# A change to a kernel

A Trainium2 kernel in Tile. Each change is traced through the code before it is run; then its result is given, and at the end why.

## The inputs

From the reference program:

~~~python
D_MODEL = 1024
BATCH = 1
SEQ = 256
DEPTH = 1
ATT_Q_HEADS = 8
ATT_KV_HEADS = 2
ATT_HEAD_DIM = 64
WINDOW = 128
ATT_BLOCK = 128
GLA_HEADS = 4
GLA_DK = 64
GLA_DV = 128
GLA_GATE_RANK = 16
GLA_GATE_NORMALIZER = 16.0
GLA_CHUNK = 64
N_EXPERTS = 32
TOP_K = 4
D_EXPERT = 1024
SWIGLU_LIMIT = 7.0
SWIGLU_ALPHA = 1.702
MOE_BLOCK = 128
NORM_EPS = 1e-6
ATT_WIDTH = ATT_Q_HEADS * ATT_HEAD_DIM
ATT_KV_WIDTH = ATT_KV_HEADS * ATT_HEAD_DIM
GLA_K_WIDTH = GLA_HEADS * GLA_DK
GLA_V_WIDTH = GLA_HEADS * GLA_DV
MIX_WIDTH = ATT_WIDTH + GLA_V_WIDTH
IN_SPLITS = (ATT_WIDTH, ATT_KV_WIDTH, ATT_KV_WIDTH, GLA_K_WIDTH, GLA_K_WIDTH, GLA_V_WIDTH, GLA_V_WIDTH, GLA_GATE_RANK)
IN_WIDTH = 2 * ATT_WIDTH + 2 * ATT_KV_WIDTH + 2 * GLA_K_WIDTH + 2 * GLA_V_WIDTH + GLA_GATE_RANK - ATT_WIDTH
HEAD_DIM = 64
NSA_HEADS = 4
NSA_W = NSA_HEADS * HEAD_DIM
NSA_CMP_LEN = 32
NSA_CMP_STRIDE = 16
NSA_CMP_HIDDEN = 256
NSA_SEL_BLOCK = 64
NSA_TOPN = 16
NSA_WINDOW = 512
MOBA_HEADS = 4
BIG = 1e9
def setup_inputs(seed=0):
    out = dict(first_inputs(seed))
    for name, value in second_inputs(seed + 1).items():
        if name != "x":
            out[name + "_2"] = value
    for name, value in third_inputs(seed + 2).items():
        if name != "x":
            out[name + "_3"] = value
    return out
def setup_inputs(seed=0):
    import zlib
    import numpy as np
    out = dict(_drawn_inputs(seed))
    spreads = {}
    factors = {'g_post_mix': 2.821,
     'g_post_ffn': 5.619,
     'sinks': 3.042,
     'b_mlp1': 4.62,
     'b_mlp2': 5.574,
     'c_3': 8.0,
     'w_ada_3': 8.0,
     'b_ada_3': 8.0,
     'norm1_3': 8.0,
     'norm2_3': 8.0,
     'w_in_3': 8.0,
     'w_ret_o_3': 8.0,
     'q_norm_3': 8.0,
     'kv_norm_3': 8.0,
     'w_uq_3': 8.0,
     'w_ukv_3': 8.0,
     'w_mla_o_3': 8.0,
     'w_out_3': 8.0,
     'w_grp_3': 8.0,
     'b_grp_3': 64.0,
     'w_exp_3': 8.0,
     'b_exp_3': 64.0,
     'w1_3': 8.0,
     'w3_3': 8.0,
     'w2_3': 8.0,
     'final_norm_3': 7.933}
    for name, (base, spread) in spreads.items():
        noise = np.random.default_rng([zlib.crc32(name.encode()), seed]).standard_normal(out[name].shape)
        drawn = base * np.exp(spread * noise) if base else spread * noise
        out[name] = __import__('jax').numpy.asarray(drawn.astype(out[name].dtype))
    for name, factor in factors.items():
        out[name] = (out[name] * factor).astype(out[name].dtype)
    return out
~~~

## The kernel

This version passes the check below. Parts that the changes do not touch are left out, as marked.

~~~python
import itertools
import math
from contextlib import ExitStack, contextmanager
import numpy as np
import concourse.bass as bass
import concourse.tile as tile
from concourse import mybir
F32 = mybir.dt.float32
F32R = mybir.dt.float32r
I32 = mybir.dt.int32
U32 = mybir.dt.uint32
AF = mybir.ActivationFunctionType
# ... lines 13 to 18 left out
P = 128
T = 256
D = 1024
KD = 8
# ... lines 23 to 25 left out
class Kern:
    def __init__(self, ctx, tc, a):
# ... lines 28 to 31 left out
        self.ring.add(ctx.enter_context(tc.tile_pool(name="ring", bufs=RING)), RING)
# ... lines 33 to 36 left out
        self.ada = ctx.enter_context(tc.tile_pool(name="ada", bufs=2))
# ... lines 38 to 48 left out
        self.iota_p = self.cload("iota_p", [P, 1], pool)
        self.iota_32 = self.cload("iota_32", [P, 1], pool)
        self.before = self.cload("before", [P, P], pool)
# ... lines 52 to 55 left out
    def banks(self, **tags):
# ... lines 57 to 77 left out
    def cload(self, name, shape, pool=None, eng=None):
# ... lines 79 to 87 left out
    def bank(self, use="x"):
        return self.ps[use].tile([P, 512], F32, tag="b", name="bank")
# ... lines 90 to 106 left out
    def wraw(self, src):
        if self.early:
            shape, w, _ = self.early.pop(0)
# ... lines 110 to 112 left out
    def wstream(self, src, nk, between=None, eng=None):
        if self.early:
            shape, w, done = self.early.pop(0)
# ... lines 116 to 134 left out
class Cycle:
    def __init__(self):
        self.pools, self.n, self.limit = [], 0, None
    def add(self, pool, bufs, turn=False):
# ... lines 139 to 147 left out
    def next(self):
        self.n += 1
        return self.pools[self.n % (self.limit or len(self.pools))]
# ... lines 151 to 162 left out
    K, N = w.shape
# ... lines 164 to 203 left out
    parts = [p if isinstance(p, tuple) else (1, p) for p in parts]
# ... lines 205 to 210 left out
class Ada:
    def __init__(self, K, c, w, b, pool=None):
        nc = K.nc
        pool = pool or K.const
        self.K, self.w = K, w
# ... lines 216 to 221 left out
    def tile(self, n, pe, wv=None):
        K, nc = self.K, self.K.nc
        wv = (K.wtile(K.a[self.w][n]) if wv is None else wv).rearrange("p (k n) -> p k n", k=KD)
        terms, ps = [], None
        if pe:
            ps = K.bank()[0:1, :256]
            for k in range(pe):
                nc.tensor.matmul(ps, self.c[:, k:k + 1], wv[:, k], start=k == 0, stop=k == pe - 1)
        if pe < KD:
            acc = self.pool.tile([P, 256], F32, tag="acc", name="acc")
            nc.vector.tensor_scalar(acc, wv[:, pe], self.c[:, pe:pe + 1], None, op0=ALU.mult)
            for k in range(pe + 1, KD):
                nc.vector.scalar_tensor_tensor(acc, wv[:, k], self.c[:, k:k + 1], acc, op0=ALU.mult, op1=ALU.add)
            terms.append((acc, K.ones[:, 0:1]))
        return n, terms, ps
# ... lines 237 to 239 left out
        K, nc = self.K, self.K.nc
# ... lines 241 to 246 left out
        ps = K.bank()
# ... lines 248 to 250 left out
        for _ in range(6):
# ... lines 252 to 254 left out
    def part(self, i):
        return self.mod[:, 8 * i:8 * i + 8]
    def tiles(self, ns, pe=lambda n: 0):
# ... lines 258 to 265 left out
    def steps(self, parts, pe=lambda n: 0):
        return self.tiles([4 * i + n for i in parts for n in range(4)], pe)
class Fill:
    def __init__(self, ad, ns):
        self.ad, self.ns, self.next, self.done = ad, ns, 0, 0
        self.w, self.ps, self.acc = [], [], []
# ... lines 272 to 274 left out
        K = self.ad.K
        for _ in range(min(m, KD * len(self.ns) - self.next)):
# ... lines 277 to 281 left out
    def copy(self):
        for i in range(len(self.acc), self.next // KD):
            acc = self.ad.pool.tile([P, 256], F32, tag="acc", name="acc")[0:1]
            self.ad.K.nc.scalar.copy(acc, self.ps[i])
            self.acc.append(acc)
# ... lines 287 to 292 left out
    ps = K.bank()[:, :T]
# ... lines 294 to 296 left out
def fold(K, sq, nk):
# ... lines 298 to 304 left out
    ps = rstd_sum(K, sq, nk)
# ... lines 306 to 309 left out
def mm_fm(K, out, w, j, x, first=True, last=True):
# ... lines 311 to 325 left out
def mm_tm(K, out, w, c, x, t, k0=0, first=True, last=True):
# ... lines 327 to 335 left out
        K.nc.tensor.matmul(out, lhsT(k), rhs(k), start=k == 0, stop=k == KD - 1)
def square_rows(K, pool, x, nk=KD):
    sq = pool.tile([P, nk, T], F32, tag="sq", name="sq")
    for k in range(0, nk, 2):
        K.nc.scalar.activation(out=sq[:, k:k + 2], in_=x[:, k:k + 2], func=AF.Square)
    return sq
def to_split(K, pool, x, shape, tag, step=2):
# ... lines 343 to 350 left out
class Sums:
    def __init__(self, K, pool, keep=None, tag="lat"):
        self.K = K
# ... lines 354 to 357 left out
        self.ps = [self.K.bank("u" if "u" in self.K.ps else "x")[:, 0:1] for _ in range(2)]
# ... lines 359 to 368 left out
    def rstd(self, eps=1e-6):
        K, nc = self.K, self.K.nc
        for t in range(2):
            nc.scalar.activation(out=self.r[:, t:t + 1], in_=self.ps[t], func=AF.Sqrt, scale=1.0 / D, bias=K.eps(eps))
        nc.vector.reciprocal(self.r, self.r)
    def rows(self):
        K = self.K
        ps = K.bank()[:, :T]
# ... lines 377 to 381 left out
    def __init__(self, K, pool, x, scale, shift, r, split=True, keep=False):
        self.K, self.pool, self.x, self.scale, self.shift, self.r, self.split = K, pool, x, scale, shift, r, split
# ... lines 384 to 401 left out
def norm_mod(K, pool, x, scale, shift, eps=1e-6, split=True):
    n = NormMod(K, pool, x, scale, shift, rstd_rows(K, pool, square_rows(K, pool, x), KD, D, eps), split)
# ... lines 404 to 407 left out
def transpose_to(K, out, x, n=P):
    K.nc.tensor.transpose(out, x, K.ident[:n, :n])
def mix1(K, ad, bm, also, then, man):
# ... lines 411 to 413 left out
    with ExitStack() as cs:
        pool = cs.enter_context(tc.tile_pool(name="m1", bufs=1))
        tmp = cs.enter_context(tc.tile_pool(name="m1t", bufs=2))
        with tc.manual_schedule(engines=MANUAL):
            next(mods)
# ... lines 419 to 421 left out
            fold(K, sq, KD)
            next(mods)
            ps = rstd_sum(K, sq, 2)
            next(mods)
            r = pool.tile([P, T], F32, name="rstd")
            nc.scalar.activation(out=r, in_=ps, func=AF.Sqrt, scale=1.0 / D, bias=K.eps(1e-6))
            nc.vector.reciprocal(r, r)
            next(mods)
            next(mods)
            A = K.const.tile([P, KD], F32, name="A1")
            nc.vector.scalar_tensor_tensor(A, ad.part(1), 1.0, g[:, 0:8], op0=ALU.add, op1=ALU.mult)
            norm = NormMod(K, pool, x, A, ad.part(0), r, keep=True)
            for k in range(KD):
                if k % 3 == 0:
                    next(mods)
# ... lines 437 to 452 left out
        b1 = K.const.tile([2 * E1, D], F32, name="b1")
# ... lines 454 to 456 left out
        rp = K.ada.tile([P, T], F32, tag="acc", name="route1_p")[:, :99]
        nc.gpsimd.dma_start(out=rp, in_=a["route1_p"])
# ... lines 459 to 467 left out
        def decays():
# ... lines 469 to 473 left out
            nc.scalar.copy(gaT, ps[:16, :T])
# ... lines 475 to 499 left out
        def attention():
# ... lines 501 to 510 left out
            nc.scalar.copy(akT, ps[:, :T])
# ... lines 512 to 514 left out
            nc.scalar.copy(av, ps[:, :T].rearrange("p (t n) -> p t n", t=2))
# ... lines 516 to 521 left out
            for t in (1, 0):
# ... lines 523 to 528 left out
                for jj in range(2):
                    ps = [K.bank().rearrange("p (j s) -> p j s", j=2) for _ in range(2)]
# ... lines 531 to 573 left out
            atts.append(to_split(K, pool, att, [P, 4, T], "att"))
        def linear():
# ... lines 576 to 588 left out
            for n in range(2):
# ... lines 590 to 593 left out
                nc.scalar.copy(v[:, :, 256 * n:256 * n + 256], ps)
# ... lines 595 to 601 left out
            ps = [K.bank()[:, :256].rearrange("p (q c i) -> p q c i", q=2, c=2) for _ in range(2)]
# ... lines 603 to 617 left out
            for c in range(3):
# ... lines 619 to 624 left out
                st = pool.tile([P, 2, P], F32, tag=("bsum", "up", "gaT")[c], name=f"state{c}")
                for q in range(2):
                    nc.vector.scalar_tensor_tensor(st[:, q], S[c][:, q], ex[2][:, q, 64 * c + 63:64 * c + 64], ps[:, q],
                                                   op0=ALU.mult, op1=ALU.add)
                S.append(st)
# ... lines 630 to 635 left out
            on = pool.tile([P, 2, 4, P], F32, name="on")
            junk = pool.tile([P, P], F32, name="junk")
            inter = [K.bank().rearrange("p (t q n) -> p t q n", t=2, q=2) for _ in range(2)]
# ... lines 639 to 645 left out
            for u in range(2):
                nc.scalar.copy(on[:, :, u::2], inter[u])
# ... lines 648 to 675 left out
            ogs.append(to_split(K, pool, og, [P, 4, T], "h"))
        att = attention()
        next(att)
        next(att)
        decays()
        weave(att, linear(), ad.steps((2, 4)), also)
        yb = [[K.bank() for _ in range(2)] for _ in range(2)]
        def output():
            for half, xs in enumerate((atts[0], ogs[0])):
# ... lines 685 to 693 left out
        nc.vector.scalar_tensor_tensor(A2, ad.part(4), 1.0, g[:, 16:24], op0=ALU.add, op1=ALU.mult)
        res = Residual(K, pool, yb)
        res.gain(ad.part(2), g[:, 8:16])
# ... lines 697 to 716 left out
        fill.copy()
    return x, A2, g, sums, wr, rp, b1, fill
class Residual:
    def __init__(self, K, pool, y, eps=1e-6):
        self.K, self.y, self.eps = K, y, eps
        self.ss = pool.tile([P, 2, 2], F32, tag="yss", name="yss")
    def square(self, t, n, junk):
        self.K.nc.scalar.activation(out=junk, in_=self.y[t][n], func=AF.Square, accum_out=self.ss[:, t, n:n + 1])
    def squares(self, pool, root=False):
        for t in range(2):
            for n in range(2):
                self.square(t, n, pool.tile([P, 2, 512], F32, tag="us", bufs=1, name="junk")[:, n])
                if root and n + t == 0:
                    self.K.nc.scalar.activation(out=pool.tile([P, 1], F32, name="root"), in_=self.ss[:, 0, 0:1], func=AF.Sqrt)
    def norm(self, pool):
        K, nc, ss = self.K, self.K.nc, self.ss
        rs = pool.tile([P, 2], F32, tag="yrs", name="yrs")
        yn = self.yn = pool.tile([P, 2, D], F32, tag="hf", name="yn")
        nc.vector.tensor_add(rs, ss[:, :, 0], ss[:, :, 1])
        nc.scalar.activation(out=rs, in_=rs, func=AF.Sqrt, scale=1.0 / D, bias=K.eps(self.eps))
# ... lines 737 to 747 left out
    def columns(self):
        self.ps = []
        for k in range(0, KD, 2):
            ps = self.K.bank().rearrange("p (k t) -> p k t", k=2)
            for j in range(2):
                for t in range(2):
                    transpose_to(self.K, ps[:, j, 128 * t:128 * t + 128], self.yn[:, t, 128 * (k + j):128 * (k + j) + 128])
            self.ps.append(ps)
    def add(self, x, k):
        for j in range(2):
# ... lines 758 to 768 stand in the diff
    f = lambda n: np.asarray(i[n])
    o["w_router"] = np.ascontiguousarray(f("w_router")[0].reshape(KD, P, E1).transpose(1, 0, 2)).reshape(P, KD * E1)
    key = E1 - 1 - np.arange(E1) + np.where(np.arange(E1) == 0, 1 << 16, 0)
# ... lines 772 to 778 stand in the diff
    o["w_mlp1"] = np.ascontiguousarray(w.transpose(0, 4, 1, 3, 2, 6, 5)).reshape(E1 * 8, P, 2048)
    b = f("b_mlp1")[0].reshape(E1, 2, 512, 2)
    o["b_mlp1"] = np.ascontiguousarray(b.transpose(1, 0, 3, 2)).reshape(2 * E1, D)
    w = f("w_mlp2")[0].reshape(E1, 4, 2, P, D)
    o["w_mlp2"] = np.ascontiguousarray(w.transpose(0, 1, 3, 2, 4)).reshape(E1 * 4, P, 2048)
    o["b_mlp2"] = np.ascontiguousarray(f("b_mlp2")[0])
    return o
def consts2():
    o = {}
    o["iota"] = np.tile(np.arange(P, dtype=np.float32), (P, 1))
    o["iota_p"] = np.arange(P, dtype=np.float32).reshape(P, 1)
    o["iota_32"] = (np.arange(P) % 32).astype(np.float32).reshape(P, 1)
    o["before"] = np.triu(np.ones((P, P), np.float32), 1)
    o["fold64"] = np.tile(np.eye(64, dtype=np.float32), (2, 1))
    o["iota64"] = (np.arange(P) % 64).astype(np.float32).reshape(P, 1)
    o["sel32"] = np.tile(np.eye(32, dtype=np.float32), (4, 1))
    return o
class Best:
    def __init__(self, K, pool, logits, n, k, room=None):
        nc = K.nc
        self.K, self.pool, self.n, self.k = K, pool, n, k
# ... lines 800 to 806 left out
        self.oh = pool.tile([P, 2, k, n], F32, name="toph") if room is None else room
# ... lines 808 to 831 left out
class Logits:
    def __init__(self, K, pool, w, b):
        self.K, self.pool, self.w, self.b, self.n = K, pool, w, b, w.shape[-1]
        self.ps = K.bank()[:self.n, :T]
# ... lines 836 to 839 left out
        self.K.nc.scalar.activation(out=self.lT, in_=self.ps, func=AF.Identity, bias=self.b)
    def rows(self):
        K, nc, n = self.K, self.K.nc, self.n
        lg = self.pool.tile([P, 2, n], F32, name="lg")
        ps = K.bank()[:, :2 * n].rearrange("p (t n) -> p t n", t=2)
# ... lines 845 to 854 left out
class Routes:
    def __init__(self, K, pool, mask, n, between=lambda: None):
        nc = K.nc
        self.K, self.n = K, n
        ps = K.bank()
# ... lines 860 to 869 left out
        self.count = pool.tile([1, n], F32, name="count")
        nc.vector.tensor_copy(self.count, ps[0:1, 64:64 + n])
    def rest(self, pool, gd, cap):
        K, nc, n = self.K, self.K.nc, self.n
        self.gd = gd
        ps = K.bank()
# ... lines 876 to 878 left out
        if cap:
            self.gp = pool.tile([P, 2, n, 2], F32R, name="gp")
            nc.scalar.copy(self.gp[:, :, :, 0], gd)
            nc.vector.tensor_tensor(self.gp[:, :, :, 1], gd, self.gp[:, :, :, 0].bitcast(F32), op=ALU.subtract)
            self.check(pool, float(cap))
        self.rankT = pool.tile([n, T], F32R, name="rankT")
        self.gateT = pool.tile([n, T], F32, name="gateT")
        nc.scalar.copy(self.rankT, ps[:n, :T])
        nc.scalar.copy(self.gateT, ps[:n, T:])
    def check(self, pool, cap):
        nc = self.K.nc
        top = pool.tile([1, 1], F32, name="topc")
        if not isinstance(cap, float):
            nc.vector.tensor_tensor(self.count, self.count, cap, op=ALU.subtract)
            cap = 0.0
        nc.vector.reduce_max(top, self.count, axis=AX.X)
        nc.vector.tensor_scalar(top, top, cap, None, op0=ALU.is_gt)
        self.over = pool.tile([1, 1], I32, name="over")
        nc.vector.tensor_copy(self.over, top)
def halves(K, pool):
    K.fold = K.cload("fold64", [P, 64], pool)
    K.iota64 = K.cload("iota64", [P, 1], pool)
class Tokens:
    def __init__(self, K, pool, hT):
        self.K, self.hT, self.ps = K, hT, {}
        self.h = pool.tile([P, 2, D], F32R, name="tokh")
        self.l = pool.tile([P, 2, D], F32R, name="tokl")
    def rows(self, q):
        n, t = q // 2, q % 2
        ps = self.ps[q] = self.K.bank()
        for k in range(4):
            transpose_to(self.K, ps[:, 128 * k:128 * k + 128], self.hT[:, 4 * n + k, 128 * t:128 * t + 128])
    def h_of(self, q):
        t, c = q % 2, slice(512 * (q // 2), 512 * (q // 2) + 512)
        self.K.nc.scalar.copy(self.h[:, t, c], self.ps[q])
# ... lines 914 to 925 left out
class Order:
    def __init__(self, K, pool, key):
        n = E1
# ... lines 929 to 935 left out
        self.cap = pool.tile([P, n], F32, name="caprow")
        self.b1 = pool.tile([P, 16, n], F32, name="b1cols")
        self.key = key
    def keep(self, mask):
        for t in range(2):
            self.nc.gpsimd.tensor_copy(self.mask[:, t], mask[:, t:t + 1].broadcast_to([P, 4, E1]))
    def make(self, K, tmp, R, b1):
        nc, n = K.nc, E1
        mask = self.mask.rearrange("p t q n -> p t (q n)")
        ps = K.bank()
# ... lines 946 to 950 left out
        nc.vector.scalar_tensor_tensor(k, ps[:, :n + 1], float(E1), self.key, op0=ALU.mult, op1=ALU.add)
        gt = tmp.tile([P, n], F32, bufs=1, name="ogt")
        nc.vector.tensor_scalar(gt, k[:, :n], k[:, n:n + 1], None, op0=ALU.is_gt)
        pos = tmp.tile([P, 1], F32, bufs=1, name="opos")
        nc.vector.reduce_sum(pos, gt, axis=AX.X)
        nc.vector.tensor_scalar(self.perm, K.iota[:, :n], pos, None, op0=ALU.is_equal)
# ... lines 957 to 959 left out
        ps = K.bank()
        nc.tensor.matmul(ps[0:1, :n], K.iota_p[:n], perm, start=True, stop=True)
        nc.vector.tensor_copy(self.ids, ps[0:1, :n])
        ps = K.bank()
        rankT = R.rankT.bitcast(F32)
        for t in range(2):
            s = slice(128 * t, 128 * t + 128)
            nc.tensor.matmul(ps[:, n * t:n * t + n], rankT[:, s], perm, start=True, stop=True)
            nc.tensor.matmul(ps[:, 64 + n * t:64 + n * t + n], R.gateT[:, s], perm, start=True, stop=True)
        nc.tensor.matmul(ps[:n, 256:512], perm, rankT, start=True, stop=True)
        nc.vector.tensor_copy(self.both.rearrange("p a t n -> p (a t n)"), ps[:, :4 * n])
# ... lines 971 to 978 stand in the diff
        nc.vector.tensor_copy(self.cap, ps[:, :n])
        R.check(self.pool, self.cap[0:1])
    def expert(self, place):
        return self.nc.values_load(self.ids[0:1, place:place + 1], engines=(mybir.EngineType.SP,), min_val=0, max_val=E1 - 1)
def bias_columns(K, b1, sel, out):
    n = sel.shape[-1]
    for half in range(2):
        r = slice(E1 * half, E1 * half + E1)
        ps = K.bank()[:, :8 * n].rearrange("p (j n) -> p j n", j=8)
        for j in range(8):
            K.nc.tensor.matmul(ps[:, j], b1[r, 128 * j:128 * j + 128], sel[r], start=True, stop=True)
        K.nc.scalar.copy(out[:, 8 * half:8 * half + 8], ps)
class Pick:
    def __init__(self, K, R, places):
        self.rank = [[R.rank[:, t, p:p + 1] for p in places] for t in range(2)]
        self.R, self.places = R, places
        self.sel = [K.sel[:E1, p:p + 1] for p in places]
        self.base = 0
# ... lines 997 to 1000 left out
class PickAt(Pick):
    def __init__(self, K, pool, R, ctr, base, cap=None):
# ... lines 1003 to 1012 left out
        if cap is not None:
            nc.vector.tensor_tensor(t2[:, 0], cap, oh, op=ALU.mult)
            nc.vector.reduce_sum(off, t2[:, 0], axis=AX.X)
        nc.vector.tensor_scalar_add(off, off, float(base))
# ... lines 1017 to 1022 left out
        nc.vector.tensor_scalar(sel, K.iota_32, ctr, None, op0=ALU.is_equal)
# ... lines 1024 to 1026 left out
        self.R, self.base = R, off
    def gate(self, e):
        return self.gates
def gather(K, pool, pk, tok, caps, out):
    nc = K.nc
    C = sum(caps)
    at = [sum(caps[:e]) for e in range(len(caps))]
    oh = pool.tile([P, 2, GATHER], F32R, tag="oh", bufs=1, name="oh")
    for t in range(2):
        for e, cap in enumerate(caps):
# ... lines 1037 to 1039 left out
    st = pool.tile([P, 4, T], F32R, tag="st", name="st")
    out += [(xg[:, :, o:o + cap], gs[:, e:e + 1], st[:, e]) for e, (o, cap) in enumerate(zip(at, caps))]
    yield
    was = None
    for k in range(KD):
        ps = K.bank()[:, :C]
# ... lines 1046 to 1049 left out
        if was:
            nc.scalar.copy(*was)
        was = xg[:, k, :C], ps
        yield
    nc.scalar.copy(*was)
    ps = K.bank()
    for e, (o, cap) in enumerate(zip(at, caps)):
# ... lines 1057 to 1060 left out
    yield
    nc.vector.tensor_copy(gs[:, :len(caps)], ps[:, :len(caps)])
    for e0 in range(0, len(caps), 2):
        some = list(enumerate(caps))[e0:e0 + 2]
        pb = K.bank().rearrange("p (e t) -> p e t", t=T)
        for e, _ in some:
# ... lines 1067 to 1098 stand in the diff
        ids = {0: 0}
        def tile_of(name, per, e, n):
            p = places[e]
            if p and p not in ids:
                ids[p] = order.expert(p)
            return row(a[name], ids[p] * per + n) if p else a[name][n]
        chains = []
        def advance():
            for c in list(chains):
                if next(c, c) is c:
# ... lines 1109 to 1116 left out
        K.ring.add(cs.enter_context(tc.tile_pool(name="morering", bufs=EXTRA)), EXTRA)
        with tc.tile_pool(name="m2p", bufs=1) as pool:
            order = Order(K, rt, rp[:, 1:34])
            b2 = K.cload("b_mlp2", [E1, D], rt)
            norm = NormMod(K, pool, x, A2, sh2, sums.rows(), split=False)
            fill.go(2)
            lg = Logits(K, pool, wr, rp[:E1, 0:1])
# ... lines 1124 to 1131 left out
            fill.copy()
# ... lines 1133 to 1140 left out
            best = Best(K, rt, lg, E1, 4, wr.rearrange("p (t k) n -> p t k n", t=2))
            tok.h_of(0)
            tok.h_of(1)
            R = Routes(K, rt, best.mask, E1, lambda: tok.l_of(0))
# ... lines 1145 to 1149 left out
        with ExitStack() as c2:
            pool = c2.enter_context(tc.tile_pool(name="m2", bufs=2))
            got = [[] for _ in GROUPS]
            def pick(g, R):
                places = GROUPS[g]
                return gather(K, pool, Pick(K, R, places), tok, [CAPS[p] for p in places], got[g])
            side = [pick(0, R)]
            def step(n=1):
                for _ in range(n):
                    while side and next(side[0], side) is side:
# ... lines 1160 to 1167 left out
            fill.copy()
            fill.columns()
            banks.close()
            c2.enter_context(K.banks(u=2, y=2, t=2, x=2))
# ... lines 1172 to 1181 left out
            for e in range(E1 + 1):
# ... lines 1183 to 1185 left out
                if e < E1:
                    g = group[e]
                    xe, gs, st = got[g][GROUPS[g].index(places[e])]
                    new = ex[e] = Expert1(K, pool, xe, gs, order.b1[:, :, places[e]], CAPS[places[e]], advance,
                                          lambda n, e=e: take("w_mlp1", 8, e, n), lambda n, e=e: take("w_mlp2", 4, e, n))
                    new.st = st
                    if e and last[e] and e + 1 < E1:
                        side.append(pick(g + 1, order))
                    if e == 1:
                        side.append(start())
                    for q in range(4):
                        new.up(0, (q,))
                        if e == q == 0:
                            R.rest(rt, best.dense(rt, best.softmax()), None)
                            made = order.make(K, rt, R, b1)
                            next(made)
# ... lines 1202 to 1205 left out
                    chains.append(new.act(0))
                else:
                    flush()
                    rest = [old.w2(2), old.w2(3)]
# ... lines 1210 to 1212 left out
                if old:
                    for q in (2, 3):
                        old.down(q, rest[q - 2] if e == E1 else None)
                    if e == E1:
                        for i in range(2):
                            K.presplit(i, KD)
                    chains.append(old.rows())
                if e < E1:
# ... lines 1221 to 1224 left out
                if old:
                    if e < E1 and last[e - 1]:
# ... lines 1227 to 1229 left out
                    side.append(scatter(K, out, old.st, *old.y))
                step()
                if e < E1:
# ... lines 1233 to 1237 left out
                    chains.append(new.act(1))
# ... lines 1239 to 1248 left out
        banks.enter_context(K.banks(x=8))
        overflow1(K, R, order.cap, b1, tok, out, res)
        with tc.tile_pool(name="m2e", bufs=1) as pool:
            res.norm(pool)
            res.columns()
    return res
class Expert1:
# ... lines 1256 to 1280 stand in the diff
        self.acting.add(half)
# ... lines 1282 to 1300 stand in the diff
            self.acting.discard(half)
        return steps()
    def down(self, q, w=None):
        K = self.K
        w = self.w2(q) if w is None else w
# ... lines 1306 to 1319 stand in the diff
                                               op1=ALU.subtract)
            yield
            self.rowed = False
        return steps()
def swiglu(K, pool, u, b, a, cap):
    nc = K.nc
    g, s, l = (pool.tile([P, 4 * WIDE], F32, tag=n, bufs=1, name=n)[:, :4 * cap].rearrange("p (c s) -> p c s", c=4)
               for n in ("sg", "ss", "sl"))
    for o, ps, v in ((g, u[0], b[0]), (l, u[1], b[1])):
# ... lines 1329 to 1336 left out
    nc.vector.scalar_tensor_tensor(a, l, 1.0, g, op0=ALU.add, op1=ALU.mult)
def overflow1(K, R, cap, b1, tok, out, res):
    nc, tc, a = K.nc, K.tc, K.a
    rv = nc.values_load(R.over[0:1, 0:1], min_val=0, max_val=1)
    with tc.If(rv > 0):
        with tc.tile_pool(name="ov1", bufs=1) as pool, ExitStack() as cs, K.own(cs, 1, 0):
# ... lines 1343 to 1349 stand in the diff
                    x, gs, st = got[0]
                    b = pool.tile([P, 16, 1], F32, tag="ovb", name="ovb")
                    bias_columns(K, b1, pk.expert.bitcast(F32), b)
                    chain = []
                    def advance():
                        if chain:
                            weave(chain.pop())
                    ex = Expert1(K, pool, x, gs, b[:, :, 0], WIDE, advance,
# ... lines 1358 to 1365 left out
                    weave(scatter(K, out, st, *ex.y))
# ... lines 1367 to 1371 left out
def rel_bucket_table():
    n = np.maximum(255 - np.arange(384), 0)
    nf = np.maximum(n, 1).astype(np.float32)
    large = 16 + (np.log(nf / np.float32(16)) / np.float32(math.log(8.0)) * np.float32(16)).astype(np.int32)
    return np.where(n < 16, n, np.minimum(large, 31))
def host3(i):
# ... lines 1378 to 1401 left out
    o["w_out2"] = np.ascontiguousarray(f("w_out")[0].reshape(4, 2, P, D).transpose(0, 2, 1, 3)).reshape(4, P, 2048)
    o["ln2"] = np.concatenate([cols(f(n)[0]) for n in ("ln1_g", "ln1_b", "ln2_g", "ln2_b")], 1)
    o["w_ff1"] = lay(f("w_ff1")[0], 256)
    o["w_ff2"] = np.ascontiguousarray(f("w_ff2")[0].reshape(16, 2, P, D).transpose(0, 2, 1, 3)).reshape(16, P, 2048)
    o["rel"] = np.ascontiguousarray(f("rel_bias").T)
    return o
def consts3():
# ... lines 1409 to 1411 left out
    o["buckets"] = ((np.arange(32)[:, None] == b[None, :]) & (dist >= 0)).astype(np.float32)
    o["future"] = np.tile(np.where(dist >= 0, 0.0, NEG).astype(np.float32), (8, 1))
    o["flip"] = np.ascontiguousarray(np.eye(P, dtype=np.float32)[::-1])
    L = [128, 64, 32, 16, 8, 4, 2, 1]
    t = np.arange(T)
    o["seg"] = np.concatenate([np.tile((t % n != 0).astype(np.float32), (P, 1)) for n in L[1:]], 1)
# ... lines 1418 to 1421 left out
def bias_maps(K, tmp, keep):
# ... lines 1423 to 1430 left out
    ps = K.bank()
# ... lines 1432 to 1436 left out
    def load(h):
# ... lines 1438 to 1441 left out
        rows.append(r)
    load(0)
    load(2)
    for _ in range(3):
        yield
    for h in range(0, 8, 2):
        ps = K.bank()
# ... lines 1449 to 1455 left out
class Attend:
    def __init__(self, K, pool, tmp):
        self.K, self.pool, self.tmp = K, pool, tmp
    def probs(self, q, k, bias, out, gate=None):
        K, nc, tmp = self.K, self.K.nc, self.tmp
        nh = 2 * len(q)
        sv = {}
        for t in (1, 0):
# ... lines 1464 to 1467 left out
            ps = [K.bank().rearrange("p (c s) -> p c s", c=2) for _ in range(2)]
# ... lines 1469 to 1482 left out
            if gate is not None:
# ... lines 1484 to 1491 left out
        for n in range(nh):
# ... lines 1493 to 1498 left out
            out.append(pn)
# ... lines 1500 to 1502 left out
def mixers2(K, x, res, bias, mixed, pool, tmp, output):
# ... lines 1504 to 1511 left out
    for k in range(0, KD, 2):
        c = slice(k, k + 2)
        res.add(x, k)
        nc.scalar.copy(xs.h[:, c], x[:, c])
        nc.vector.tensor_tensor(xs.l[:, c], x[:, c], xs.h[:, c].bitcast(F32), op=ALU.subtract)
    pair = [P, 2, T]
    def put(k0, src, n=2):
        s = slice(k0, k0 + n)
        nc.scalar.copy(mixed.h[:, s], src)
        nc.vector.tensor_tensor(mixed.l[:, s], src, mixed.h[:, s].bitcast(F32), op=ALU.subtract)
    def proj(n):
        parts = K.wstream(a["w_in2"][n], KD)
        ps = K.bank().rearrange("p (c t) -> p c t", c=2)
# ... lines 1525 to 1528 left out
        parts = K.wstream(a["w_in2"][n], KD)
        ps = K.bank().rearrange("p (t n) -> p t n", t=2)
# ... lines 1531 to 1533 left out
    def kept(ps, name, scale=1.0):
# ... lines 1535 to 1554 left out
    at = Attend(K, pool, tmp)
    wbias = lambda h0: (lambda n, S: bias[:, h0 + n, 256 - S:])
    def values(po, n, terms):
        o = po[64 * (n % 2):64 * (n % 2) + 64, n // 2]
        for i, (v, p) in enumerate(terms):
# ... lines 1560 to 1565 left out
    def hgrn():
# ... lines 1567 to 1585 left out
        for l, n in enumerate((128, 64, 32, 16, 8, 4, 2, 1, 0)):
# ... lines 1587 to 1612 left out
            for t in range(1 if n == 128 else 2):
                ts = slice(128, 256) if n == 128 else slice(128 * t, 128 * t + 128)
                ss = slice(0, 128) if n == 128 else ts
                ps = [K.bank()[:, :256].rearrange("p (c t) -> p c t", c=2) for _ in range(2)]
# ... lines 1617 to 1648 left out
        ps = K.bank().rearrange("p (c t) -> p c t", c=2)
# ... lines 1650 to 1658 left out
    def compress():
        kvps = proj(2)
        blks = []
        for v in range(2):
# ... lines 1663 to 1665 left out
            nc.scalar.copy(kv[:, :T], kvps[:, v])
# ... lines 1667 to 1676 left out
            nc.scalar.copy(two[:, :, 0], blk)
            nc.vector.tensor_tensor(two[:, :, 1], blk, two[:, :, 0].bitcast(F32), op=ALU.subtract)
            blks.append(two.rearrange("p l h n -> p l (h n)"))
        yield
        hid = [pool.tile([P, 2, 15], F32, name=f"hid{v}") for v in range(2)]
        for v in range(2):
# ... lines 1683 to 1691 left out
            nc.scalar.copy(h, ps)
# ... lines 1693 to 1701 left out
        ps = K.bank()
# ... lines 1703 to 1705 left out
        ps = K.bank()
# ... lines 1707 to 1709 left out
    def nsa():
# ... lines 1711 to 1720 left out
        for t, S in ((0, 7), (1, 15)):
# ... lines 1722 to 1724 left out
            ps = [K.bank() for _ in range(2)]
# ... lines 1726 to 1788 left out
        ps = K.bank().rearrange("p (c t) -> p c t", c=2)
# ... lines 1790 to 1805 left out
        ps = K.bank().rearrange("p (c t) -> p c t", c=2)
# ... lines 1807 to 1814 left out
    for _ in gated():
        next(cv)
    weave(nsa(), compress(), hgrn(), cv, moba())
def mix2(K, x, res, bias, ad, man):
    nc, tc, a = K.nc, K.tc, K.a
    ada = ad.steps((1, 0, 4, 3))
    with ExitStack() as cs:
# ... lines 1822 to 1835 left out
        with tc.tile_pool(name="n1", bufs=1) as pool, tc.tile_pool(name="n1t", bufs=2) as tmp:
# ... lines 1837 to 1839 left out
        tmp = cs.enter_context(tc.tile_pool(name="n2t", bufs=2))
# ... lines 1841 to 1913 left out
        late.append(ad.tile(9, KD))
# ... lines 1915 to 1933 left out
class LayerNorm:
    def __init__(self, K, pool, x, xn, yb, g, b):
        self.K, self.x, self.xn, self.yb, self.g, self.b = K, x, xn, yb, g, b
        self.st = pool.tile([P, 2, 2, 6], F32, name="lnst")
# ... lines 1938 to 1940 left out
        K, nc, xn, mv = self.K, self.K.nc, self.xn, self.mv
# ... lines 1942 to 1956 left out
        nc, x, g, b, ps = self.K.nc, self.x, self.g, self.b, self.ps[k // 2]
# ... lines 1958 to 2013 left out
def mix3(K, x, sums, ad, late, g, early, man):
# ... lines 2015 to 2018 left out
    rest = ad.tiles((10, 11))
    with ExitStack() as cs:
        pool = cs.enter_context(tc.tile_pool(name="p3", bufs=1))
        tmp = cs.enter_context(tc.tile_pool(name="p3t", bufs=2))
# ... lines 2023 to 2050 left out
        ps = proj(1)
# ... lines 2052 to 2091 left out
        parts = K.wstream(a["w_ukv"][0], 2)
# ... lines 2093 to 2098 left out
        parts = K.wstream(a["w_ukv"][1], 2)
# ... lines 2100 to 2105 left out
        def attention():
            for c in range(0, KD, 4):
# ... lines 2108 to 2136 left out
                for q in range(2):
                    po = K.bank().rearrange("p (c t) -> p c t", c=2)
                    pn = []
                    for n in (2 * q, 2 * q + 1):
# ... lines 2141 to 2144 left out
                        pn.append(tmp.tile([P, 384], F32, tag="pn", name="pn"))
# ... lines 2146 to 2177 left out
        def head(hd):
# ... lines 2179 to 2190 left out
            st = tmp.tile([P, 384], F32, tag="pn", name="st")
# ... lines 2192 to 2211 left out
            if not yr:
                yr.append(Split(pool.tile([P, KD, T], F32R, tag="qn", name="yrh"), pool.tile([P, KD, T], F32R, name="yrl")))
# ... lines 2214 to 2252 left out
        was = None
# ... lines 2254 to 2258 left out
        for n in range(4):
# ... lines 2260 to 2265 left out
            was = n, ps
# ... lines 2267 to 2273 left out
def moe3(K, x, r, A2, sh2, g2, wr, br, fin, ad, ex, banks, man):
    nc, tc, a = K.nc, K.tc, K.a
    with ExitStack() as cs:
# ... lines 2277 to 2307 left out
        with ExitStack() as c3:
# ... lines 2309 to 2339 left out
            for e in range(33):
# ... lines 2341 to 2373 left out
                if prev:
# ... lines 2375 to 2379 left out
                    if n % 2:
                        _, gs, st = got[n // 4]
# ... lines 2382 to 2401 left out
        with K.banks(x=8):
# ... lines 2403 to 2412 left out
        self.K, self.pool = K, pool
# ... lines 2414 to 2428 left out
        nc, pool, K = self.K.nc, self.pool, self.K
# ... lines 2430 to 2445 left out
def gather3(K, pool, R, tok, e0, out):
    nc = K.nc
    ne, cap = 4, CAP3
# ... lines 2449 to 2457 left out
    st = pool.tile([P, 2, T], F32R, tag="st", name="st")
# ... lines 2459 to 2461 left out
        ps = K.bank().rearrange("p (h e s) -> p h e s", h=2, e=ne)
# ... lines 2463 to 2469 left out
    ps = K.bank()
# ... lines 2471 to 2481 left out
    nc.vector.tensor_scalar(st, pb, K.iota64, None, op0=ALU.is_equal)
class Expert3:
    def __init__(self, K, pool, xg, y, w13, w2):
        self.K, self.pool, self.xg, self.y, self.w13, self.w2 = K, pool, xg, y, w13, w2
# ... lines 2486 to 2489 left out
        K, nc = self.K, self.K.nc
# ... lines 2491 to 2500 left out
    def keep(self):
        self.us = self.pool.tile([P, 512], F32, tag="us", name="us")
        self.K.nc.scalar.copy(self.us, self.u)
    def fold(self):
        K, nc = self.K, self.K.nc
        self.ps = K.bank()[:, :256].rearrange("p (c s) -> p c s", c=4)
# ... lines 2507 to 2509 left out
        nc, ps = self.K.nc, self.ps
# ... lines 2511 to 2514 left out
        K, nc = self.K, self.K.nc
# ... lines 2516 to 2519 left out
def scatter3(K, pool, add, gs, st, y, n):
    nc = K.nc
    yl = pool.tile([P, D], F32R, tag="yl", bufs=1, name="yl")[:n]
    yh = pool.tile([P, D], F32R, tag="yh", bufs=1, name="yh")[:n]
# ... lines 2524 to 2528 left out
    was = None
    for k in range(0, KD, 2):
        ps = K.bank().rearrange("p (k t) -> p k t", k=2)
# ... lines 2532 to 2537 left out
        was = k, ps
        yield
    add(*was)
def overflow3(K, R, tok, x, g2, sums):
    nc, tc, a = K.nc, K.tc, K.a
    rv = nc.values_load(R.over[0:1, 0:1], min_val=0, max_val=1)
    with tc.If(rv > 0):
        with tc.tile_pool(name="ov3", bufs=1) as pool:
# ... lines 2546 to 2551 left out
            with tc.For_i(0, 32) as e:
                for base in range(CAP3, T, CAP3):
# ... lines 2554 to 2556 left out
                    x3, gs, st = got[0]
# ... lines 2558 to 2578 left out
def program(tc, a):
    with ExitStack() as ctx:
        K = Kern(ctx, tc, a)
        nc = K.nc
        with K.scope("c3"):
            c3 = K.const
            kept = K.dram.tile([P, 8, T], F32, name="kept")
            with K.scope("c1"), tc.tile_pool(name="ada1", bufs=3) as pool:
# ... lines 2587 to 2589 left out
                banks, man = ExitStack(), ExitStack()
# ... lines 2591 to 2612 left out
    for part in (host1(inputs), host2(inputs), host3(inputs), host4(inputs),
                 consts1(), consts2(), consts3(), consts4()):
# ... lines 2615 to 2623 left out
~~~

## The check

Each version is built for the chip and then run in the instruction-level simulator with its race detector on. The run must end, and the outputs must be finite and agree with the reference within bounds. A version can fail by a data race, a semaphore race, a deadlock, NaN or inf, wrong values, a read of memory that it has not written, or a refusal by the build. The simulator fills memory that was never written with NaN and refuses most reads of bytes that still belong to an earlier tile. Tile gives a tile its slot at its first write; tiles of one tag take their slots in the order in which the code first writes them, while other ready work may be reordered; a deadlock over slots is found when the kernel is built.

## Change 1, to the kernel above

~~~diff
--- before.py
+++ after.py
@@ -758,11 +758,18 @@
             self.K.nc.vector.scalar_tensor_tensor(x[:, k + j], self.ps[k // 2][:, j], self.s[:, k + j:k + j + 1], x[:, k + j],
                                                   op0=ALU.mult, op1=ALU.add)
 E1 = 32
-WIDE, NARROW, WIDES = 128, 64, 5
-CAPS = [WIDE] * WIDES + [NARROW] * (E1 - WIDES)
-GROUPS = ([(0,)] + [(n, WIDES + 2 * n - 2, WIDES + 2 * n - 1) for n in range(1, WIDES)]
-          + [tuple(range(n, min(n + 4, E1))) for n in range(3 * WIDES - 2, E1, 4)])
+WIDE, NARROW, SLIM = 128, 64, 32
+WIDES, NARROWS = 5, 11
+CAPS = [WIDE] * WIDES + [NARROW] * NARROWS + [SLIM] * (E1 - WIDES - NARROWS)
 GATHER = 2 * WIDE
+def grouped():
+    w, n, s = (iter([p for p in range(1, E1) if CAPS[p] == c]) for c in (WIDE, NARROW, SLIM))
+    out = [(0,)]
+    for kinds in [(s, n, w, s), (s, n, n, s)] * 4:
+        out.append(tuple(p for k in kinds for p in [next(k, None)] if p is not None))
+    rest = [*w, *n, *s]
+    return out + [tuple(rest[i:i + 4]) for i in range(0, len(rest), 4)]
+GROUPS = grouped()
 EXTRA = 4
 def host2(i):
     o = {}
@@ -772,7 +779,7 @@
     p = np.zeros((P, 99), np.float32)
     p[:E1, 0] = f("b_router").reshape(E1)
     p[:, 1:33], p[:, 33] = key, np.tile(key, 4)
-    p[:, 34:98] = np.tile(np.eye(64, dtype=np.float32), (2, 1))
+    p[:, 34:98] = np.kron(np.eye(2), np.tile(np.eye(32), (2, 1)))
     p[:, 98] = np.arange(P) % 64
     o["route1_p"] = p
     w = f("w_mlp1")[0].reshape(E1, 4, 2, P, 2, 512, 2)
@@ -971,8 +978,10 @@
         nc.scalar.copy(self.rankT, ps[:n, 256:512])
         yield
         cap = tmp.tile([P, 1], F32, bufs=1, name="ocap")
-        nc.vector.tensor_scalar(cap, pos, float(CAPS.count(WIDE)), float(WIDE - NARROW), op0=ALU.is_lt, op1=ALU.mult)
-        nc.vector.tensor_scalar_add(cap, cap, float(NARROW))
+        more = tmp.tile([P, 1], F32, bufs=1, name="omore")
+        nc.vector.tensor_scalar(cap, pos, float(WIDES), float(WIDE - NARROW), op0=ALU.is_lt, op1=ALU.mult)
+        nc.vector.tensor_scalar(more, pos, float(WIDES + NARROWS), float(NARROW - SLIM), op0=ALU.is_lt, op1=ALU.mult)
+        nc.vector.scalar_tensor_tensor(cap, more, float(SLIM), cap, op0=ALU.add, op1=ALU.add)
         nc.vector.tensor_scalar(gt[:n], K.ident[:n, :n], cap[:n], None, op0=ALU.mult)
         ps = K.bank()
         nc.tensor.matmul(ps[:, :n], K.ones[:n], gt[:n], start=True, stop=True)
@@ -1067,32 +1076,35 @@
             nc.tensor.matmul(pb[:, e - e0], pk.sel[e].broadcast_to([pk.sel[e].shape[0], P]), pk.slots(), start=True, stop=True)
         yield
         for e, cap in some:
-            slot = K.iota64 if cap == NARROW else K.iota_p
+            slot = {WIDE: K.iota_p, NARROW: K.iota64, SLIM: K.iota_32}[cap]
             if pk.base == 0:
                 nc.vector.tensor_scalar(st[:, e], pb[:, e - e0], slot, None, op0=ALU.is_equal)
             else:
                 nc.vector.tensor_scalar(st[:, e], pb[:, e - e0], pk.base, slot, op0=ALU.subtract, op1=ALU.is_equal)
 def scatter(K, out, st, yh, yl):
     nc = K.nc
-    was = None
+    was = []
+    halves = yh.shape[-1] < D
     for t in range(2):
+        s = st[:, 128 * t:128 * t + 128]
+        ps = [K.bank() for _ in range(2)]
+        for i, y in enumerate((yh, yl)):
+            for n in range(2):
+                if halves:
+                    r = slice(64 * n, 64 * n + 64)
+                    nc.tensor.matmul(ps[n], s[r], y[r], start=i == 0, stop=i == 1)
+                else:
+                    nc.tensor.matmul(ps[n], s, y[:, 512 * n:512 * n + 512], start=i == 0, stop=i == 1)
         for n in range(2):
-            ps = K.bank()
             c = slice(512 * n, 512 * n + 512)
-            s = st[:, 128 * t:128 * t + 128]
-            nc.tensor.matmul(ps, s, yh[:, c], start=True, stop=False)
-            nc.tensor.matmul(ps, s, yl[:, c], start=False, stop=True)
-            if was:
-                nc.vector.tensor_add(*was)
-            was = out[:, t, c], out[:, t, c], ps
-            yield
-    nc.vector.tensor_add(*was)
+            nc.vector.tensor_add(out[:, t, c], out[:, t, c], ps[n])
+        yield
 def moe1(K, x, sums, wr, rp, b1, fill, A2, sh2, gt2, gpost, banks, man, then):
     nc, tc, a = K.nc, K.tc, K.a
     with ExitStack() as cs:
         rt = cs.enter_context(tc.tile_pool(name="route", bufs=1))
         out = rt.tile([P, 2, D], F32, name="moe")
-        K.fold, K.iota64 = rp[:, 34:98], rp[:, 98:99]
+        K.fold32, K.iota64 = rp[:, 34:98], rp[:, 98:99]
         places = [p for g in GROUPS for p in g]
         group = [g for g, ps in enumerate(GROUPS) for _ in ps]
         last = [e == E1 - 1 or group[e + 1] > group[e] for e in range(E1)]
@@ -1256,25 +1268,28 @@
     def __init__(self, K, pool, x, gs, b1, cap, advance, w1, w2):
         self.K, self.pool, self.x, self.gs, self.b1, self.cap = K, pool, x, gs, b1, cap
         self.advance, self.w1, self.w2 = advance, w1, w2
-        self.parts = P // cap
+        self.banks = 2 if cap == WIDE else 1
+        self.parts = 2 if cap == SLIM else 1
         self.a = pool.tile([P, KD * WIDE], F32, tag="a", name="a")[:, :KD * cap].rearrange("p (k s) -> p k s", k=KD)
         self.acting, self.rowed = set(), False
+    def product(self, out, x, w, n, k):
+        m, cap = self.parts, self.cap
+        r = 0 if self.banks == 2 else 64 * n + cap * (k % m)
+        self.K.nc.tensor.matmul(out[n % self.banks][r:r + cap], x[:, k], w[:, k % 2, 512 * n:512 * n + 512],
+                                start=k < m, stop=k >= KD - m)
     def products(self, out, x, q, w):
-        m, cap = self.parts, self.cap
         w = w.rearrange("p (k n) -> p k n", k=2)
-        for n in range(2):
-            for j in range(2):
-                k = 2 * q + j
-                r = slice(cap * (k % m), cap * (k % m) + cap)
-                self.K.nc.tensor.matmul(out[n][r], x[:, k], w[:, j, 512 * n:512 * n + 512], start=k < m, stop=k >= KD - m)
-            if n == 0:
+        for j in range(2):
+            for n in range(2):
+                self.product(out, x, w, n, 2 * q + j)
+            if j == 0:
                 self.advance()
     def up(self, half, tiles=(0, 1, 2, 3)):
         K = self.K
         for q in tiles:
             w = self.w1(4 * half + q)
             if q == 0:
-                self.u = [K.bank("u" if "u" in K.ps else "x") for _ in range(2)]
+                self.u = [K.bank("u" if "u" in K.ps else "x") for _ in range(self.banks)]
             self.products(self.u, self.x, q, w)
     def act(self, half):
         K, nc, cap = self.K, self.K.nc, self.cap
@@ -1282,19 +1297,22 @@
         u = self.u
         def steps():
             us = self.pool.tile([P, 2, 512], F32, tag="us", bufs=1, name="us")
-            nc.scalar.copy(us[:, 0], u[0])
-            nc.vector.tensor_copy(us[:, 1], u[1])
+            for n in range(self.banks):
+                (nc.scalar.copy, nc.vector.tensor_copy)[n](us[:, n], u[n])
             yield
-            tr = []
-            for n in range(2):
-                ps = K.bank("t" if "t" in K.ps else "x")[:, :4 * cap].rearrange("p (c s) -> p c s", c=4)
+            ps = [K.bank("t" if "t" in K.ps else "x") for _ in range(self.banks)]
+            for n in range(self.banks):
                 for c in range(4):
                     part = us[:, n, 128 * c:128 * c + 128]
                     if self.parts > 1:
-                        nc.tensor.matmul(ps[:, c], part, K.fold, start=True, stop=True)
+                        nc.tensor.matmul(ps[n][:, 64 * c:64 * c + 64], part, K.fold32, start=True, stop=True)
                     else:
-                        transpose_to(K, ps[:, c], part)
-                tr.append(ps)
+                        transpose_to(K, ps[n][:, 128 * c:128 * c + 128], part)
+            if self.banks == 2:
+                tr = [p.rearrange("p (c s) -> p c s", c=4) for p in ps]
+            else:
+                tr = ps[0][:, :8 * cap].rearrange("p (c n s) -> p c n s", c=4, n=2)
+                tr = [tr[:, :, n] for n in range(2)]
             yield
             b = [self.b1[:, 8 * half + 4 * n:8 * half + 4 * n + 4] for n in range(2)]
             yield from swiglu(K, self.pool, tr, b, self.a[:, 4 * half:4 * half + 4], cap)
@@ -1306,14 +1324,14 @@
         while q // 2 in self.acting:
             self.advance()
         if q == 0:
-            self.yp = [K.bank("y" if "y" in K.ps else "x") for _ in range(2)]
+            self.yp = [K.bank("y" if "y" in K.ps else "x") for _ in range(self.banks)]
         self.products(self.yp, self.a, q, w)
     def rows(self):
         nc = self.K.nc
         self.rowed = True
         def steps():
-            yh, yl = self.y = [self.pool.tile([P, D], F32R, tag=n, bufs=1, name=n) for n in ("yh", "yl")]
-            for n in range(2):
+            yh, yl = self.y = [self.pool.tile([P, D], F32R, tag=n, bufs=1, name=n)[:, :512 * self.banks] for n in ("yh", "yl")]
+            for n in range(self.banks):
                 c = slice(512 * n, 512 * n + 512)
                 nc.scalar.activation(out=yh[:, c], in_=self.yp[n], func=AF.Copy, scale=self.gs)
                 nc.vector.scalar_tensor_tensor(yl[:, c], self.yp[n], self.gs, yh[:, c].bitcast(F32), op0=ALU.mult,
@@ -1343,7 +1361,7 @@
             ctr = pool.tile([P, 1], F32, name="ctr")
             nc.vector.memset(ctr, 0.0)
             with tc.For_i(0, E1) as e:
-                for base in range(0, T - NARROW, WIDE):
+                for base in range(0, T - SLIM, WIDE):
                     pk = PickAt(K, pool, R, ctr, base, cap)
                     got = []
                     weave(gather(K, pool, pk, tok, (WIDE,), got))
~~~

### Trace

1. Hunks in order.
   - Constants: `SLIM = 32`. `CAPS` becomes 5×128, 11×64, 16×32. `GROUPS` comes from `grouped()`.
   - `host2`: columns 34:98 of `route1_p` become a two-block fold.
   - `Order.make`: a third cap level through the new tile `omore`.
   - `gather`: the `st` slot column is chosen by cap.
   - `scatter`: two x banks per trip, with 64-row contractions for the half-width layout.
   - `moe1`: `K.fold` becomes `K.fold32`.
   - `Expert1`: `banks`/`parts`, `product`, `products`, `up`, `act`, `down` and `rows` may use one PSUM bank.
   - `overflow1`: the loop bound becomes `T - SLIM`.

2. Groups by hand. w = 1..4, n = 5..15, s = 16..31. The trips give (16,5,1,17), (18,6,7,19), (20,8,2,21), (22,9,10,23), (24,11,3,25), (26,12,13,27), (28,14,4,29) and (30,15,31), where one `next(k, None)` is exhausted and filtered. `rest` is empty. That is 1+7·4+3 = 32 places, each once. The largest sum is 32+64+128+32 = 256 = `GATHER`, and the largest size is 4, which fits `st` `[P, 4, T]`. Nine groups cover `group`/`last`. `order.b1[:, :, places[e]]` and `ids` index by place, so a non-monotonic order is harmless.

3. Cap arithmetic. pos 0..4: cap 64, more 32, result (32+32)+64 = 128. pos 5..15: cap 0, more 32, result 64. pos 16..31: 32. This agrees with `CAPS`. `omore` is written in full before `scalar_tensor_tensor` reads it, and `cap` is both in1 and output with identical patterns.

4. PSUM layout in `product`.
   - WIDE: `out[n][0:128]`, start at k=0, stop at k=7.
   - NARROW: one bank, r = 0 for n=0 and 64 for n=1, m=1. Start at k=0 covers quadrants 0-1 for n=0 and 2-3 for n=1.
   - SLIM: r = 64n + 32(k%2). k=0 starts quadrants 0 and 2, k=1 starts 1 and 3; k=6 and 7 stop them.

   Does one start erase another group's bits in the shared bank? The Trainium skill's PSUM page has `first_mm` clear the bank only over the quadrants written, and these sets are disjoint. All 128 rows × 512 columns are written before the copy reads `u[0]`. All these matmuls contract 128 rows, so they share a row tile and differ only in column tile, which may share a bank.

5. Is an output starting at partition 32 or 96 legal? The TensorE page allows start partitions 0/32/64/96, and 32 output rows fit one column strip. The old code used only 0 and 64 here, so 96 is new to the build, but it is within that rule.

6. `act` for NARROW. Row 64n+s holds slot s, features of half n. Transposing chunk c gives `ps[0][:, 128c + 64n + s]`. The view `(c n s)` over 512 columns reads exactly that.
   SLIM: the fold is `kron(eye(2), tile(eye(32),(2,1)))`, shape (128,64), with row 64n+32m+s mapped to column 32n+s. Output lands at 64c+32n+s, and the view over `8*cap` = 256 columns has c stride 64 and n stride 32. Both k-parities are summed. Each chunk is a single start/stop matmul, so repeated starts in the bank lose nothing: bits are cleared, not data.
   WIDE keeps two t banks. Both fit t=2.

7. `swiglu` now reads both halves from one t bank. If its hidden lines use two engines, Tile orders same-bank pairs across engines. Its bias slices `8*half + 4*n` are unchanged.

8. `rows`. With one bank, `yh` and `yl` are the first 512 columns, and only those are written. `scatter` tests `yh.shape[-1] < D`: 512 < 1024 selects halves, and the reads are `y[r]`, 64 × 512, all written. In the WIDE and overflow cases the width is 1024 and the full path is taken.

9. `scatter` numbers, NARROW. n=0 uses rows 0-63 of `s` and `y` into `ps[0]`; n=1 uses rows 64-127 into `ps[1]`. Operand bases match, 64 with 64. SLIM rows 0-63 hold both parities of half 0, and `iota_32` (p%32) selects both, so the contraction sums them. NARROW uses `iota64` = p%64. Ranks at or above the cap match no slot.
   Do the two row tiles collide in a bank? The PSUM page warns about different row tiles in one bank × quadrant. Order: i=0 n=0 bank A, n=1 bank B, i=1 A, then B. Each bank sees only one row tile. At t=1 the banks are reused after the adds that read them, so earlier matmuls have completed.

10. Bank supply. `K.banks(u=2, y=2, t=2, x=2)`. `scatter` takes two x banks and emits both adds before yielding, so it holds none across a yield; the old form held one across. `side` runs its head to the end, so no gather with a pending `was` overlaps it. No slot cycle appears. Its yields fall from four to two, so it drains earlier, which can only bring its reads of `yh`/`yl` ahead of the next `rows` writes. `advance()` still happens once per `products`.

11. Does the gate column `gs` cover all rows? `rows` needs gate(r%32) for SLIM and gate(r%64) for NARROW. The filling lines 1057 to 1060 are left out. For cap 64 they already had to fill 128 rows in copies, because `st` and the old `rows` used all of them. Whether the repeat is general in cap cannot be seen, and no printed line shows otherwise. The same holds for the `oh` lines 1037 to 1039.

12. Names. `K.iota_32` is loaded in `Kern`, `iota_p` too. `K.iota64` and `K.fold32` come from `rp`. No printed user of `K.fold` remains in `moe1`; `halves` sets `K.fold` for its own callers. The local `halves` in `scatter` shadows nothing that function calls.

13. Overflow. SLIM caps of 32 for places 16..31 lie near the mean load of 1024/32 = 32, so this branch may now be taken. `range(0, 224, 128)` is 0, 128; offsets from cap 32 cover ranks 32..287, enough for 256 tokens. `R.check` compares against the new `cap` row. The expert there is WIDE with 8 x banks, and it needs at most u 2, t 2, y 2 and later scatter 2, with earlier ones released by their reads.

14. Weighing. Layouts, fold matrix, caps, groups and zero regions all agree. The riskiest new access is the shared bank written at `r = 64 * n + cap * (k % m)`, closed by disjoint quadrants with their own start at `k < m`. What remains uncertain is the hidden `gs` replication for cap 32, the build's view of base partition 96, and the overflow branch if taken. The forecast is a pass.

Verdict before the run: it passes the check (chance of passing: 77 in 100).

### Result

The version passed the check. It also gave the right result on a Trainium2 chip.

## Why change 1 passed

A near version deadlocked:

~~~text
DeadlockException: Deadlock detected!
Tile st_6711 (needed by I-6843, InstTensorScalarPtr from kernel.py::1081) is waiting for a slot of tag 'st' (without tag= or offset=, a tile's tag is its name) of pool 'm2' (bufs=2); all of that tag's slots are held by st_5991, st_6490.
Tile bank_6848 (needed by I-6850, InstMatmult from kernel.py::1097) is waiting for a slot of tag 'b' of pool 'psx' (bufs=2); all of that tag's slots are held by bank_6840, bank_6845.
[cut]
~~~

From that version to this one:

~~~diff
--- before.py
+++ after.py
@@ -766,5 +766,5 @@
     w, n, s = (iter([p for p in range(1, E1) if CAPS[p] == c]) for c in (WIDE, NARROW, SLIM))
     out = [(0,)]
-    for kinds in [(s, n, w, s), (s, n, s, s)] * 4:
+    for kinds in [(s, n, w, s), (s, n, n, s)] * 4:
         out.append(tuple(p for k in kinds for p in [next(k, None)] if p is not None))
     rest = [*w, *n, *s]
~~~

The fragile spot is the `st` tag of pool `m2`, which has two slots. When the last expert of a group begins, `side.append(pick(g + 1, order))` queues the next gather. Only later in that trip does `side.append(scatter(K, out, old.st, *old.y))` queue the preceding expert's scatter, and `next(side[0], side)` serves the queue from its head.

In a group of three or more, that scatter reads the same group's `st`, so the older slot can become free. In a group of one it reads the previous group's `st`, so the gather needs a third slot before that read is issued.

The near version's `(s, n, s, s)` makes groups (31,11,4), (12,), (13,14,15). `st_5991` and `st_6490` are likely those of the first two, and `st_6711` that of (13,14,15). `bank_6848` is needed by the full-width matmul of `scatter`, which fits WIDE place 4. The held `bank_6840` and `bank_6845` are likely the gather's two `pb` banks, waiting for the writes of `st`.

`(s, n, n, s)` uses up the NARROW places sooner and gives sizes 1, seven fours and 3. The only singleton, group 0, is kept off this path by `if e and last[e]`. The slot rule is the checker's stated one; the message shows the cycle.

The trace in hindsight. The forecast was right, but the reasons miss the risk that the near version exposes. Step 2 listed the nine groups correctly and tested coverage, the 256 sum and the size limit of 4, not the smallest size. Step 10 closed slots with "No slot cycle appears" after looking only at x banks; the statement holds for this version, but `st` with bufs=2 was never counted. Step 14 named the shared-bank layout as riskiest.



Step 11 rested on left-out lines for `gs` and `oh`, and step 7 on those of `swiglu`. The pass settles the `gs` doubt for cap 32 for the checked inputs, and the build's acceptance of output base 96. It does not show whether the overflow branch ran. The chip's right result is reported separately.

To carry over. When a change regroups work whose tiles rotate through two slots, find the smallest group and check that the last reader of the group before it is queued ahead of the first write for the group after it.
